# A change to a kernel

A Trainium2 kernel in raw Bass. Each change is traced through the code before it is run; then its result is given, and at the end why.

## The inputs

From the reference program:

~~~python
D_MODEL = 2048
BATCH = 1
SEQ = 256
DEPTH = 2
MIX_WIDTH = D_MODEL
EPS = 1e-6
LRU_WIDTH = MIX_WIDTH // 2
LRU_BLOCKS = 8
LRU_BLOCK_W = LRU_WIDTH // LRU_BLOCKS
CONV_W = 4
LRU_C = 8.0
MLSTM_WIDTH = MIX_WIDTH // 2
MLSTM_HEADS = 4
MLSTM_DV = MLSTM_WIDTH // MLSTM_HEADS
MLSTM_DK = MLSTM_DV // 2
MLSTM_QK = MLSTM_HEADS * MLSTM_DK
MLSTM_CHUNK = 128
AB_IN = 2 * LRU_WIDTH + 2 * MLSTM_QK + 2 * MLSTM_WIDTH + 2 * MLSTM_HEADS
SB_HEADS = 16
SB_HEAD_DIM = MIX_WIDTH // SB_HEADS
SB_BLOCK = 128
FFN_HIDDEN = ((8 * D_MODEL // 3 + 255) // 256) * 256
kernel_name = "hybrid_rglru_mlstm_stickbreaking_adaln"
_drawn_inputs = setup_inputs
def setup_inputs(seed: int = 0) -> dict:
    key = jax.random.key(seed)
    ks = jax.random.split(key, 24)
    f32 = jnp.float32
    ne, no = (DEPTH + 1) // 2, DEPTH // 2
    def nrm(k, shape, scale):
        return jax.random.normal(k, shape, f32) * scale
    u = jax.random.uniform(ks[13], (ne, LRU_WIDTH), f32, 0.9, 0.999)
    mlstm_gate_b = jnp.stack([nrm(ks[14], (ne, MLSTM_HEADS), 0.1),
                              jax.random.uniform(ks[15], (ne, MLSTM_HEADS), f32, 3.0, 6.0)], axis=1)
    return {
        "x": nrm(ks[0], (BATCH, SEQ, D_MODEL), 1.0),
        "c": nrm(ks[1], (BATCH, D_MODEL), 1.0),
        "ada_w": nrm(ks[2], (DEPTH, 2, D_MODEL, 3 * D_MODEL), 0.5 * D_MODEL ** -0.5),
        "ada_b": nrm(ks[3], (DEPTH, 2, 3 * D_MODEL), 0.02),
        "norm_g": 1.0 + nrm(ks[4], (DEPTH, 2, D_MODEL), 0.02),
        "final_g": 1.0 + nrm(ks[5], (D_MODEL,), 0.02),
        "ffn_w1": nrm(ks[6], (DEPTH, D_MODEL, FFN_HIDDEN), D_MODEL ** -0.5),
        "ffn_w3": nrm(ks[7], (DEPTH, D_MODEL, FFN_HIDDEN), D_MODEL ** -0.5),
        "ffn_w2": nrm(ks[8], (DEPTH, FFN_HIDDEN, D_MODEL), FFN_HIDDEN ** -0.5),
        "ab_w_in": nrm(ks[9], (ne, D_MODEL, AB_IN), D_MODEL ** -0.5),
        "ab_w_out": nrm(ks[10], (ne, MIX_WIDTH, D_MODEL), MIX_WIDTH ** -0.5),
        "lru_conv_w": nrm(ks[11], (ne, CONV_W, LRU_WIDTH), CONV_W ** -0.5),
        "lru_conv_b": nrm(ks[12], (ne, LRU_WIDTH), 0.02),
        "lru_gate_w": nrm(ks[16], (ne, 2, LRU_BLOCKS, LRU_BLOCK_W, LRU_BLOCK_W), LRU_BLOCK_W ** -0.5),
        "lru_gate_b": nrm(ks[17], (ne, 2, LRU_WIDTH), 0.02),
        "lru_lambda": jnp.log(u) - jnp.log1p(-u),
        "mlstm_gate_b": mlstm_gate_b,
        "mlstm_norm_g": 1.0 + nrm(ks[18], (ne, MLSTM_WIDTH), 0.02),
        "sb_w_qkv": nrm(ks[19], (no, D_MODEL, 3 * SB_HEADS * SB_HEAD_DIM), D_MODEL ** -0.5),
        "sb_w_out": nrm(ks[20], (no, SB_HEADS * SB_HEAD_DIM, D_MODEL), (SB_HEADS * SB_HEAD_DIM) ** -0.5),
    }
def setup_inputs(seed=0):
    import zlib
    import numpy as np
    out = dict(_drawn_inputs(seed))
    spreads = {}
    factors = {'norm_g': 4.498,
     'final_g': 7.544,
     'lru_conv_b': 8.0,
     'lru_gate_b': 8.0,
     'mlstm_norm_g': 27.36}
    for name, (base, spread) in spreads.items():
        noise = np.random.default_rng([zlib.crc32(name.encode()), seed]).standard_normal(out[name].shape)
        drawn = base * np.exp(spread * noise) if base else spread * noise
        out[name] = __import__('jax').numpy.asarray(drawn.astype(out[name].dtype))
    for name, factor in factors.items():
        out[name] = (out[name] * factor).astype(out[name].dtype)
    return out
~~~

## The kernel

This version passes the check below. Parts that the changes do not touch are left out, as marked.

~~~python
from contextlib import ExitStack
import concourse.bass as bass
from concourse import mybir
ALU = mybir.AluOpType
ACT = mybir.ActivationFunctionType
AX = mybir.AxisListType
F32 = mybir.dt.float32
F32R = mybir.dt.float32r
P = 128
T = 256
D = 2048
KT = D // P
# ... lines 13 to 21 left out
GROUPS = [16, 16, 12]
CH = 4
HALF = D // 2
HK = KT // 2
NEVER = -1e30
STRIPS, STRIP = 4, 32
CREDIT = 4
# ... lines 29 to 32 left out
QUAD = 4
# ... lines 34 to 47 left out
VARIANCE_AT, SPREAD_AT = 6, 10
QUARTER = D // 4
# ... lines 50 to 55 stand in the diff
FULL_PE = {0: [("gate_sums", None)], 1: [("gate_rows", None)], 3: [("head", 0)], 5: [("head", 1)], 7: [("head", 2)], 9: [("head", 3)],
           11: [("head", 4)], 12: [("lru", 0)], 13: [("head_roots", None)], 14: [("lru", 1)],
# ... lines 58 to 74 left out
def run_stream(eng, body, between):
    def bodies(first, count, kind, pair=0, units=0, q=0, i0=0):
        with eng.Fori(0, count) as i:
            body(i + first, kind, q, i + i0, i * (units // 2) + pair, units)
    def ffn(first, layer):
        up, down, gates, values = f"up{layer}", f"down{layer}", f"gates{layer}", f"values{layer}"
# ... lines 81 to 118 left out
        else:
# ... lines 120 to 122 left out
            body(b + UP[2], down + "short", 2, 0, 70, 2, turn=True)
            body(b + UP[2] + 1, down + "short", 2, 1, 71, 2)
            body(b + UP[2] + 2, down + "short", 2, 2, 0, 0)
            body(b + UP[2] + 3, down + "short", 2, 3, 0, 0, last=True)
    between("start", None)
    between("prologue", None)
    for j in range(6):
        body(IN0 + j, FULL[j // 2], 0, j % 2, 0, 0)
    body(OUT0, "out0", 0, 0, 37, 2, True)
    body(OUT0 + 1, "out0", 0, 1, 38, 2)
    body(OUT0 + 2, "out0", 0, 2, 39, 2)
    body(OUT0 + 3, "out0", 0, 3, 40, 0, last=True)
    between("norm", 1)
    ffn(FFN0, 0)
# ... lines 137 to 147 stand in the diff
    body(OUT1, "out1", 0, 0, 85, 2, True)
    bodies(OUT1 + 1, DOWN - 2, "out1", 86, 2, i0=1)
    body(OUT1 + DOWN - 1, "out1", 0, DOWN - 1, 0, 0, last=True)
# ... lines 151 to 154 left out
    return n + (s + 2) // CH, (s + 2) % CH
def units_at(s, units, kind=""):
# ... lines 157 to 164 stand in the diff
def splits_ahead(n, s, kind, units, raw_start):
    if kind in FULL:
# ... lines 167 to 178 left out
def token_down(kind):
    return kind[:5] == "down1"
def is_pair(kind):
    return kind[:5] == "gates" or kind[:6] == "values"
# ... lines 183 to 193 left out
    return fresh and kind in NORM_OF
def raw_start_next(units, last):
    return last and units >= 0
def bass_trunk(nc, xT, c_row, wts, ada, ada_b, norm_g, wgate, conv, lru_w, lru_b, lam, gate_b, mnorm_g, final_g, rows, out):
    with ExitStack() as ctx:
# ... lines 199 to 202 left out
        ps = ctx.enter_context(nc.psum_tensor("ps", [P, 8, 512], F32))
# ... lines 204 to 213 left out
        whigh = sb("whigh", [P, 4, HALF], F32R)
        wlow = sb("wlow", [P, 4, HALF], F32R)
# ... lines 216 to 219 left out
        work = sb("work", [P, 34, T])
# ... lines 221 to 252 left out
        names = """c_loaded c_spread norm_consts_loaded small_loaded lru_w_loaded stored
# ... lines 254 to 264 left out
            masks_ready strips_clear strip_pick_ready gates_summed gate_halves gate_rows forget_abs forget_exp forget_log
            decay_rows rows_written rows_spread rstd_written gate_cols gate_cols_read m_scores_raw m_weights m_masked m_scored m_products m_floor_ready m_den_abs m_normed
# ... lines 267 to 273 stand in the diff
        O, X, Y = (work[:, i:i + 8, :] for i in (8, 16, 24))
        GW, XC = lru_space[:, 0:8, :], lru_space[:, 8:16, :]
        def flat(ap):
            return ap.rearrange("p a t -> p (a t)")
        silu_gates = flat(work[:, 0:4, :]).rearrange("p (j n) -> p j n", j=2)
        hidden_tokens = flat(work[:, 4:8, :]).rearrange("p (j n) -> p j n", j=2)
        blocks_turned = flat(work[:, 8:12, :])
        hidden_landing = work[:, 28:32, :]
        def work_tile(i):
            return flat(work[:, bass.ds(i, 1), :])
        vtok = [flat(work[:, 16 + 4 * j:20 + 4 * j, :]) for j in range(2)]
        m_weight = flat(work[:, 24:27, :])[:, 0:T + P]
        m_score = flat(work[:, 24:27, :])[:, T + P:2 * (T + P)]
# ... lines 287 to 289 left out
            return head2_squares[:, :] if h == 2 else work[:, 30 + h, :]
# ... lines 291 to 296 stand in the diff
            return tuple(work_r[:, i + 3 * w:i + 3 * w + 3, :].rearrange("p a t -> p (a t)").rearrange("p (h n) -> p h n", h=2) for i in (28, 16))
        def s_tmp(w):
            return flat(work[:, 22 + 3 * w:25 + 3 * w, :]).rearrange("p (h n) -> p h n", h=2)
# ... lines 300 to 302 left out
        head_rstd = flat(mid_space[:, HM:HM + 2, :, :].rearrange("p a b t -> p (a b) t")).rearrange("p (h t) -> p h t", h=HM)
# ... lines 304 to 306 left out
        x_tokens = flat(work[:, 12:28, :]).rearrange("p (j n) -> p j n", j=2)
        gate_row = flat(x[:, 0:8, :])
        final_row = flat(x[:, 8:16, :])
        scaled_sum = flat(work[:, 28:32, :]).rearrange("p (j n) -> p j n", j=2)
# ... lines 311 to 364 left out
        def _(sp):
# ... lines 366 to 376 left out
            def full_body(n):
                for s in range(CH):
                    sp.wait_ge(S["halves_multiplied"], n * 8 + 2 * s + 2 + CREDIT)
# ... lines 380 to 386 left out
            def body(n, kind, q, i, pair, units, fresh=False, inner={}, last=False, turn=False, stage=None):
                if kind in FULL:
                    return full_body(n)
                for s in range(CH):
                    if units >= 0:
                        held = place_of(s, starts_raw(kind, fresh))
                        if starts_raw(kind, fresh) and held < 2:
                            sp.wait_ge(S["halves_multiplied"], n * 8 + 2 * held + 2 + CREDIT)
                        else:
                            sp.wait_ge(S["low_ready"], n * 8 + 2 * held + 2)
                        chunk = place_of(s, raw_start_next(units, last)) + CH + KT
                        sp.dma_start(raw[:, s, :], wts[bass.ds(n * CH + chunk, 1), :, :].rearrange("a p n -> p (a n)"))\
                          .then_inc(weight_loaded[s], 16)
                    for u in units_at(s, units, kind):
                        sp.wait_ge(S["unit_done"], pair * 2 + u + 1)
                        sp.dma_start(adaw[:, u % 2, :], ada[bass.ds(pair * 2 + u, 1), :, :].rearrange("a p n -> p (a n)"))\
                          .then_inc(ada_loaded[u % 2], 16)
# ... lines 404 to 437 left out
        def _(pool):
# ... lines 439 to 450 left out
            def squares(norm):
                done = 31 * (norm - 1)
                pool.wait_ge(S["variance_ready"], norm)
                pool.wait_ge(S["chunks_evicted"], LAST_UPDATE[norm] * CH + 1 + CREDIT)
                pool.memset(squares_sum, 0.0).then_inc(S["square_step"], 1)
                def squared(m):
                    xm = x[:, bass.ds(m, 1), :].rearrange("p a t -> p (a t)")
                    pool.wait_ge(S["chunks_evicted"], m + LAST_UPDATE[norm] * CH + 1 + CREDIT)
                    pool.wait_ge(S["square_step"], m * 2 + done + 1)
                    pool.tensor_tensor(square, xm, xm, ALU.mult).then_inc(S["square_step"], 1)
                with pool.Fori(0, KT - 1) as m:
                    squared(m)
                    pool.wait_ge(S["square_step"], m * 2 + done + 2)
                    pool.tensor_tensor(squares_sum, squares_sum, square, ALU.add).then_inc(S["square_step"], 1)
            def between(name, c):
# ... lines 466 to 473 left out
                elif name == "scores":
                    for w in range(2):
                        pool.wait_ge(S["s_softplus"], c * 2 + w + 1)
                        for h in range(2):
                            for block in (slice(0, P), slice(T, T + P)):
                                m = s_soft(w)[:, h, block]
                                pool.affine_select(out=m, in_=m, compare_op=ALU.is_gt, fill=0.0, base=0,
                                                   pattern=[[1, P]], channel_multiplier=-1).then_inc(S["s_masked"], 1)
# ... lines 482 to 489 left out
        def _(act):
# ... lines 491 to 502 left out
            def tokens_tile(norm, m):
                if m >= 12:
                    act.wait_ge(S["chunks_evicted"], LAST_UPDATE[norm] * CH + m + 1 + CREDIT)
                act.activation(tokens[:, m, 0:T], x[:, m, :], ACT.Copy, scale=slope[:, m:m + 1]).then_inc(S["tokens_ready"], 1)
            def full_body(n, kind, i):
                for s in range(CH):
# ... lines 509 to 515 left out
                    act.wait_ge(S["halves_multiplied"], n * 8 + 2 * s + 2 + CREDIT)
                    if kind == "o":
                        act.activation(O[:, m, :], chunk, ACT.Tanh, scale=0.5).then_inc(S["chunks_evicted"], 1)
# ... lines 519 to 526 left out
            def body(n, kind, q, i, pair, units, fresh=False, inner={}, last=False, turn=False, stage=None):
                if kind in FULL:
                    return full_body(n, kind, i)
                for s in range(CH):
                    if last and s == (2 if token_down(kind) else CH - 1):
# ... lines 532 to 534 left out
                    spare = last and token_down(kind)
                    if token_down(kind) and q == 0 and i == 0:
                        rows_stage(s)
                    if turn and s == 0 and not is_pair(kind):
                        tile, count = turned_quad(kind, q, i)
# ... lines 540 to 547 stand in the diff
                        act.activation(mid[:, tile:tile + QUAD, 0, :], hidden_landing, ACT.Copy).then_inc(S["hidden_high"], QUAD)
                    if kind[:5] == "gates" and s == 3:
                        tile, count = quad(kind, q, i)
                        act.wait_ge(S["halves_multiplied"], n * 8 + 8 + CREDIT)
                        act.wait_ge(S["chunks_evicted"], n * CH + CREDIT)
# ... lines 553 to 556 left out
                        act.sem_inc(S["chunks_evicted"], CH)
                    if raw_start_next(units, last):
                        norm = NORM_BEHIND[kind]
                        if s == 0:
                            act.wait_ge(S["slope_ready"], norm + KT)
                            act.wait_ge(S["chunks_evicted"], LAST_UPDATE[norm] * CH + 12 + CREDIT)
                            act.activation(tokens[:, :, T], mod_vec(3 * norm), ACT.Copy).then_inc(S["tokens_ready"], 1)
                        for m in TOKEN_TILES[s][0]:
                            tokens_tile(norm, m)
                    if kind in STORED and not (starts_raw(kind, fresh) and s < 2):
# ... lines 567 to 573 stand in the diff
                        if starts_raw(kind, fresh) and s == 1:
                            act.activation(work[:, 2, :], work[:, 0, :], ACT.Silu, bias=raw_col[:, 0:1]).then_inc(S["silu_ready"], 1)
                        else:
# ... lines 577 to 582 stand in the diff
                        for m in TOKEN_TILES[s][1]:
                            tokens_tile(norm, m)
                    for stage_ in inner.get(s, ()):
                        between(*stage_)
            def norm(i):
                act.wait_ge(S["chunks_evicted"], LAST_UPDATE[i] * CH + KT + CREDIT)
                act.activation(last_square, x[:, KT - 1, :], ACT.Square).then_inc(S["last_squared"], 1)
                act.wait_ge(S["variance_ready"], i + 1)
                act.activation(rstd[:, :], ps[:, 7, 0:2], ACT.Sqrt, scale=1.0 / D, bias=epsb[:, 0:1]).then_inc(S["std_ready"], 1)
                tokens_tile(i, KT - 1)
                for k in range(KT):
# ... lines 594 to 599 stand in the diff
                    act.wait_ge(S["hidden_ready"], turned_quad(kind, q, i)[1])
                for a, b in [(a, b) for a in range(4) for b in range(4)][first:behind]:
                    src = blocks_turned[32 * a:32 * a + 32, :].rearrange("f (j m c) -> f m j c", j=2, m=QUAD)[:, :, :, 32 * b:32 * b + 32]
                    dst = hidden_landing[32 * b:32 * b + 32, :, :].rearrange("f m (j t) -> f m j t", t=P)[:, :, :, 32 * a:32 * a + 32]
                    act.activation(dst, src, ACT.Copy).then_inc(S["blocks_moved"], 1)
# ... lines 605 to 613 left out
            def last_tokens():
                for j in range(2):
# ... lines 616 to 620 left out
                    for first, width in OUT_PARTS[:2]:
                        part = x_tokens[:, j, first:first + width]
                        act.activation(part, part, ACT.Copy, scale=rstd[:, j:j + 1]).then_inc(S["final_ready"], 1)
            def between(name, c):
                if name == "start":
                    act.sem_inc(S["high_ready"], OUT0 * 8)
# ... lines 627 to 630 left out
                elif name == "prologue":
# ... lines 632 to 640 left out
                    act.activation(tri_r[:, :], tri[:, :], ACT.Copy).then_inc(S["masks_ready"], 1)
                    act.activation(minus_r[:, :], minus[:, :], ACT.Copy).then_inc(S["masks_ready"], 1)
                    act.activation(ident_r[:, :], ident[:, :], ACT.Copy).then_inc(S["masks_ready"], 1)
                    act.activation(shut_r[:, :], shut[:, :], ACT.Copy).then_inc(S["masks_ready"], 1)
                    act.wait_ge(S["variance_ready"], 1)
                    act.activation(rstd_full, ps[:, 7, 0:T], ACT.Sqrt, scale=1.0 / D, bias=epsb[:, 0:1]).then_inc(S["std_ready"], 1)
                    for dst, src in ((wg[:, :, :], wgate), (convw[:, :, :], conv), (lrub[:, :, :], lru_b), (lamb[:, :], lam),
                                     (gb[:, :], gate_b), (mng[:, :], mnorm_g)):
                        act.dma_start(dst, src).then_inc(S["small_loaded"], 16)
# ... lines 650 to 653 left out
                    for b in range(4):
                        act.wait_ge(S["qk_summed"], b + 1)
                        act.activation(flat(work[:, 2 * b:2 * b + 2, :]), ps[:, b, :], ACT.Copy).then_inc(S["chunks_evicted"], 1)
                elif name == "gate_sums":
                    act.wait_ge(S["gates_summed"], 1)
                    act.wait_ge(S["strips_clear"], 1)
                    for j in range(STRIPS):
                        rows_j = slice(j * STRIP, j * STRIP + 2 * HM)
                        act.activation(gate_sum[rows_j, :], ps[rows_j, 4, 0:T], ACT.Copy).then_inc(S["gate_halves"], 1)
                elif name == "gate_rows":
                    act.dma_start(flat(GW), lru_w).then_inc(S["lru_w_loaded"], 16)
                    act.wait_ge(S["lam_abs"], 1)
                    act.activation(lamt[:, 1, :], lamt[:, 0, :], ACT.Exp, scale=-1.0).then_inc(S["lam_exp"], 1)
                    act.wait_ge(S["forget_abs"], 1)
                    act.activation(row(2), row(1), ACT.Exp, scale=-1.0).then_inc(S["forget_exp"], 1)
# ... lines 669 to 708 left out
                elif name == "mlstm_low":
                    for j in range(0, 8, 4):
                        act.wait_ge(S["m_out"], j + 4)
                        act.activation(mid[:, j:j + 4, 0, :], O[:, j:j + 4, :], ACT.Copy).then_inc(S["m_high"], 1)
                elif name == "lru":
                    act.wait_ge(S["lam_ready"], 1)
                    for n in (2 * c, 2 * c + 1):
# ... lines 716 to 718 left out
                        act.activation(r, r, ACT.Tanh, scale=0.5, bias=lrub[:, 0, n:n + 1]).then_inc(S["lru_tanh"], 1)
# ... lines 720 to 736 left out
                elif name == "scores":
# ... lines 738 to 743 left out
                    for w in range(2):
                        act.wait_ge(S["s_exp1"], c * 2 + w + 1)
                        act.activation(s_tmp(w), s_tmp(w), ACT.Ln, bias=ones[:, 0:1]).then_inc(S["s_log"], 1)
                elif name == "soft_parts":
                    for w in range(2):
                        act.wait_ge(S["s_masked"], (c * 2 + w) * 4 + 4)
                        act.activation(s_parts(w)[0], s_soft(w), ACT.Copy).then_inc(S["s_soft_high"], 1)
                elif name in ("sums", "last_sums"):
                    for w in range(2):
                        act.wait_ge(S["s_logits"], c * 2 + w + 1)
                        act.activation(s_tmp(w), ps[:, 4 + 2 * w:6 + 2 * w, 0:T + P], ACT.Exp).then_inc(S["s_probs"], 1)
                elif name in ("values", "last_values"):
                    for w in range(2):
                        act.wait_ge(S["s_out"], c * 2 + w + 1)
                        act.activation(mid[:, bass.ds(c * 4 + 2 * w, 2), 0, :],
                                       ps[:, 4 + 2 * w, :].rearrange("p (h t) -> p h t", h=2), ACT.Copy).then_inc(S["s_high"], 1)
            run_stream(act, body, between)
        @block.vector
        def _(dve):
# ... lines 763 to 772 left out
            def add_unit(place, u, first):
                if u == 0 and first is not None:
                    dve.wait_ge(S["mod_added"], first)
                dve.tensor_tensor_reduce(out=place, in0=place, in1=cact[:, :], scale=1.0, scalar=0.0, op0=ALU.mult,
                                         op1=ALU.add, accum_out=dots[:, u:u + 1]).then_inc(S["unit_done"], 1)
            def add_to_mod(first, units):
                dve.wait_ge(S["unit_done"], first + units + 2)
                columns = mod[:, bass.ds(first, units)]
                dve.tensor_tensor(columns, columns, dots[:, 0:units], ALU.add).then_inc(S["mod_added"], units)
# ... lines 782 to 787 left out
            def sum_halves(dst, s):
                dve.tensor_reduce(dst, halves_sum(s), AX.X, ALU.add).then_inc(S["chunks_evicted"], 1)
            def update_x(n, s, kind, q, i):
# ... lines 791 to 797 left out
                dve.scalar_tensor_tensor(tmp, ps[:, s, 0:T], gate, xm, ALU.mult, ALU.add).then_inc(S["half_added"], 1)
                dve.wait_ge(S["half_added"], count + 1)
                dve.scalar_tensor_tensor(xm, ps[:, s, T:2 * T], gate, tmp, ALU.mult, ALU.add).then_inc(S["chunks_evicted"], 1)
# ... lines 801 to 819 left out
            def body(n, kind, q, i, pair, units, fresh=False, inner={}, last=False, turn=False, stage=None):
                if kind in FULL:
                    return full_body(n, kind)
                for s in range(CH):
# ... lines 824 to 838 left out
                    if not is_pair(kind) and not token_down(kind):
                        dve.wait_ge(S["halves_multiplied"], n * 8 + 2 * s + 2 + CREDIT)
                    if kind[:6] == "values" and s == 3:
                        tile, count = quad(kind, q, i)
                        dve.wait_ge(S["halves_multiplied"], n * 8 + 8 + CREDIT)
# ... lines 844 to 848 left out
                        dve.wait_ge(S["chunks_evicted"], n * CH + CREDIT)
                        dve.sem_inc(S["chunks_evicted"], CH)
                    elif is_pair(kind) or last and token_down(kind):
                        pass
                    elif token_down(kind):
                        if s < 2:
                            dve.wait_ge(S["chunks_evicted"], n * CH + s + CREDIT)
                            dve.sem_inc(S["chunks_evicted"], 1)
                        elif s == 3 and not (q == 2 and i == 2):
                            token_update(n, q, i)
                    elif kind in STORED:
                        first, tiles, number, numbers, factor = STORED[kind]
                        dst = work_tile(i * tiles + (first + s))
                        if raw_start and s < 2:
                            rescaled(NORM_OF[kind], dst, s)
                            dve.wait_ge(S["raw_scaled"], 2 * (NORM_OF[kind] - 1) + s + 1)
# ... lines 865 to 879 stand in the diff
                            if raw_start and s == 0:
                                rescaled(NORM_OF[kind], work[:, 0, :], 0)
                                dve.wait_ge(S["raw_scaled"], 2 * (NORM_OF[kind] - 1) + 1)
                                dve.sem_inc(S["chunks_evicted"], 1)
                            else:
                                sum_halves(work[:, j, :], s)
                        else:
# ... lines 887 to 889 left out
                            if raw_start and s == 1:
                                rescaled(NORM_OF[kind], work[:, 4, :], 1)
                                dve.wait_ge(S["raw_scaled"], 2 * (NORM_OF[kind] - 1) + 2)
                                dve.sem_inc(S["chunks_evicted"], 1)
# ... lines 894 to 896 left out
                            else:
                                sum_halves(work[:, 4 + j, :], s)
                                dve.wait_ge(S["silu_ready"], count + 1)
                                dve.wait_ge(S["chunks_evicted"], n * CH + s + 1 + CREDIT)
# ... lines 901 to 912 left out
                    if kind[:6] == "values" and s == 3 and i < PAIRS[q] - 1:
# ... lines 914 to 916 left out
                        dve.transpose(blocks_turned, flat(work[:, 4:8, :])).then_inc(S["blocks_ready"], 1)
# ... lines 918 to 937 left out
            def x_stage(first):
                for a, b in [(a, b) for a in range(4) for b in range(4)][first:first + 2]:
                    src = x[32 * a:32 * a + 32, :, :].rearrange("p k (j t) -> p k j t", j=2)[:, :, :, 32 * b:32 * b + 32]
                    dst = x_tokens[32 * b:32 * b + 32, :, :].rearrange("p j (k f) -> p k j f", f=P)[:, :, :, 32 * a:32 * a + 32]
                    dve.transpose(dst, src).then_inc(S["x_turned"], 1)
            def token_bank(i):
                return i % 2 * 2
            def scale_tokens(i, j):
                def blocks(ap):
                    return ap.rearrange("t (m p) -> t m p", p=P)
                gates = gate_row.rearrange("t (p m) -> t m p", m=KT)[:, 4 * i:4 * i + 4, :]
                dve.tensor_tensor(blocks(scaled_sum[:, j, :]), blocks(ps[:, token_bank(i) + j, :]), gates, ALU.mult)\
                   .then_inc(S["token_scaled"], 1)
            def add_tokens(q, i, j):
                dve.wait_ge(S["token_scaled"], 2 * (q * DOWN + i) + j + 1)
                part = x_tokens[:, j, quarter(i)]
                dve.tensor_tensor(part, part, scaled_sum[:, j, :], ALU.add).then_inc(S["token_added"], 1)
            def token_update(n, q, i):
                dve.wait_ge(S["gate_spread"], 16)
                dve.wait_ge(S["x_turned"], 4 * 4)
                dve.wait_ge(S["halves_multiplied"], n * 8 + 8 + CREDIT)
# ... lines 959 to 961 left out
                dve.sem_inc(S["chunks_evicted"], 2)
# ... lines 963 to 978 left out
            def last_tokens():
                for j in range(2):
# ... lines 981 to 985 left out
                    dve.tensor_reduce(rstd[:, j:j + 1], square_sums[:, j, :], AX.X, ALU.add).then_inc(S["last_summed"], 1)
# ... lines 987 to 1047 left out
            def between(name, c):
# ... lines 1049 to 1185 left out
                elif name == "lru_out":
                    dve.wait_ge(S["chunks_evicted"], (IN0 + 4) * CH + c + 1 + CREDIT)
# ... lines 1188 to 1193 left out
                elif name == "scores":
                    for w in range(2):
                        z = ps[:, 4 + 2 * w:6 + 2 * w, 0:T + P]
                        dve.wait_ge(S["s_log"], c * 2 + w + 1)
                        dve.scalar_tensor_tensor(s_soft(w), z, 0.0, s_tmp(w), ALU.max, ALU.add).then_inc(S["s_softplus"], 1)
                elif name == "soft_parts":
                    for w in range(2):
                        high, low = s_parts(w)
                        dve.wait_ge(S["s_soft_high"], c * 2 + w + 1)
                        dve.tensor_tensor(low, s_soft(w), high.bitcast(F32), ALU.subtract).then_inc(S["s_soft_low"], 1)
# ... lines 1204 to 1211 left out
        def _(pe):
            def fresh_half(n, kind):
                src = mid if kind[:3] == "out" else hn
                pe.wait_ge(S["chunks_evicted"], n * CH + 2)
                pe.wait_ge(S["low_ready"], n * 8 + 3)
                for kk in range(KT):
                    if kk == HK:
                        pe.wait_ge(S["low_ready"], n * 8 + 4)
                    if kind == "out0":
                        if kk == 0:
                            pe.wait_ge(S["lru_in"], LT)
                        pe.wait_ge(S["mixer_low"], kk // 4 + 1 if kk < 8 else kk - 8 + 3)
                    elif kind == "out1":
# ... lines 1225 to 1228 left out
                        pe.wait_ge(S["s_low"], kk // 2 + 1 + 2)
                    w = slice(kk % HK * P, kk % HK * P + P)
                    for s in range(2):
                        half = 2 * s + kk // HK
# ... lines 1233 to 1272 left out
            def token_products(src, kk, j, bank_, half, k, final, spare=False):
                tok = slice(j * P, j * P + P)
                high, low = split_place(half, HALF, spare)
                w = slice(k * 512, k * 512 + 512)
                for first, a, b in ((kk == 0, 0, high), (False, 0, low), (False, 1, high)):
                    ins = pe.matmul(ps[:, bank_, :], src[:, kk, a, tok], b[:, w], start=first, stop=kk == final and a == 1,
                                    skip_group_check=True)
                return ins
            def tokens_body(n, kind, q, i, turn, inner, last, stage):
# ... lines 1282 to 1299 stand in the diff
                                ins = token_products(mid if down else hn, kk, j, first_bank + j, (2 * s + h) % 4, k, 3 * CH - 1 if short else KT - 1)
                        ins.then_inc(S["halves_multiplied"], 1)
                        if turn and s == 0 and h == 0 and down:
                            turn_quad(kind, q, i)
                    for stage_ in inner.get(s, ()):
# ... lines 1305 to 1314 left out
            def start_tile(k):
# ... lines 1316 to 1328 left out
                        ins.then_inc(S["v_summed"], 1)
# ... lines 1330 to 1336 stand in the diff
                if starts_raw(kind, fresh):
                    raw_pair(n, kind)
                elif fresh:
                    fresh_half(n, kind)
                src = mid if kind[:3] in ("out", "dow") else hn
                kts = GROUPS[2] if "short" in kind else KT
                turn_behind = kts - QUAD - 5
                for s in range(2 if fresh else 0, CH):
# ... lines 1345 to 1351 stand in the diff
                        awaits_tokens = starts_raw(kind, fresh) and s == 2
                        for k in range(min(HK, kts - h * HK)):
                            kk = h * HK + k
                            if awaits_tokens:
                                pe.wait_ge(S["hn_ready"], KT * (NORM_OF[kind] - 1) + kk + 1)
                            if kind[:4] == "down":
                                if kk >= kts - 4 or kk % 4 == 0:
                                    first = q * GROUPS[0] + int(kind[4]) * FT
# ... lines 1360 to 1371 stand in the diff
                        ins.then_inc(S["halves_multiplied"], 1)
                    for stage_ in inner.get(s, ()):
                        between(*stage_)
# ... lines 1375 to 1391 left out
            def between(name, c):
                if name == "start":
                    pe.sem_inc(S["halves_multiplied"], CREDIT)
# ... lines 1395 to 1425 left out
                elif name == "head":
# ... lines 1427 to 1429 left out
                    if c == 0:
# ... lines 1431 to 1435 left out
                        pe.wait_ge(S["chunks_evicted"], CREDIT)
# ... lines 1437 to 1463 left out
                elif name == "lru":
                    pe.wait_ge(S["lru_w_loaded"], 16)
                    gw = flat(GW).rearrange("p (g n e) -> p g n e", g=2, n=LT)
# ... lines 1467 to 1470 left out
                    for n in (2 * c, 2 * c + 1):
                        pe.wait_ge(S["conv_ready"], n + 1)
                        for g, gate in enumerate(lru_gates(n)):
                            ins = pe.matmul(gate, gw[:, g, n, :], XC[:, n, :], start=True, stop=True)
                        ins.then_inc(S["lru_gates_ready"], 1)
# ... lines 1476 to 1481 stand in the diff
                            pe.matmul(ps[:, 4 + h, 0:T], k[:, 0:P], q, start=True, stop=False, skip_group_check=True)
                            ins = pe.matmul(ps[:, 4 + h, T:T + P], k[:, P:T], q[:, P:T], start=False, stop=False,
                                            skip_group_check=True)
                        ins.then_inc(S["s_scores"], 1)
                elif name == "sums":
                    for w in range(2):
                        pe.wait_ge(S["s_soft_low"], c * 2 + w + 1)
# ... lines 1489 to 1496 left out
                        ins.then_inc(S["s_logits"], 1)
                elif name == "values":
                    pe.wait_ge(S["chunks_evicted"], (c * 3 + (IN1 + 3)) * CH + CREDIT)
                    for w in range(2):
                        pe.wait_ge(S["s_probs"], c * 2 + w + 1)
                        for h in range(2):
                            dst = ps[:, 4 + 2 * w, h * T:h * T + T]
# ... lines 1504 to 1510 left out
def kernel(x, c, ada_w, ada_b, norm_g, final_g, ffn_w1, ffn_w3, ffn_w2, ab_w_in, ab_w_out, lru_conv_w, lru_conv_b,
# ... lines 1512 to 1515 left out
    def chunks(w):
# ... lines 1517 to 1525 left out
    def token_chunks(w):
# ... lines 1527 to 1531 left out
    def put_ffn(layer):
        first = 0
        for n in GROUPS:
# ... lines 1535 to 1537 left out
            put(np.stack([chunks(w1[layer][:, lead]), chunks(w3[layer][:, lead])], axis=1).reshape(2 * plain, P, D))
            for m in range(first + plain, first + n, 4):
                for w in (w1, w3):
                    put(token_chunks(w[layer][:, m * P:m * P + 512]))
            put(chunks(w2[layer][cols]) if layer == 0 else token_downs(w2[layer][cols]))
            first += n
    put(w_in[:, 2048:4096].reshape(KT, P, D))
    put(chunks(w_in[:, 4096:5120]))
    put(chunks(w_in[:, :2048]))
    w_out = np.asarray(ab_w_out)[0]
    put(chunks(np.concatenate([w_out[1024:], w_out[:1024]])))
# ... lines 1549 to 1555 stand in the diff
    def cols(a, lead):
        a = np.asarray(a).reshape(lead, -1, P)
# ... lines 1558 to 1585 left out
~~~

## The check

Each version is built for the chip and then run in the instruction-level simulator with its race detector on. The run must end, and the outputs must be finite and agree with the reference within bounds. A version can fail by a data race, a semaphore race, a deadlock, NaN or inf, wrong values, a read of memory that it has not written, or a refusal by the build. The simulator fills memory that was never written with NaN and refuses most reads of bytes that still belong to an earlier tile.

## Change 1, to the kernel above

~~~diff
--- before.py
+++ after.py
@@ -50,6 +50,7 @@
 OUT_PARTS = [(0, 768), (768, 768), (3 * QUARTER, QUARTER)]
 X_TURN = {("gates", 0): 0, ("gates", 2): 2, ("values", 1): 4}
 UPDATES = {"out0": 0, "down0": KT, "out1": KT * 4}
+ATTENTION = ("vs", "qtok", "ktok")
 STORED = {"q": (0, 0, 0, 8, float(DH) ** -0.5), "k": (4, 0, 4, 8, 1.0)}
 FULL = ("o", "x_branch", "y_branch")
 FULL_UNITS = (2, 2, 2, 2, 2, 3, 1, 2, 1, 2, 2, 2, 1, 1, 1, 1, 1, 2, 2, 2, 2, 2, 2, 2)
@@ -137,11 +138,11 @@
     between("norm", 2)
     body(IN1, "q", 0, 0, 72, 2, True)
     body(IN1 + 1, "k", 0, 0, 73, 4)
-    with eng.Fori(0, 3) as g:
+    for g in range(3):
         b = g * 3 + (IN1 + 2)
         body(b, "vs", 0, g, g * 3 + 75, 2, inner={1: [("scores", g)]})
-        body(b + 1, "q", 0, g + 1, g * 3 + 76, 2, inner={0: [("soft_parts", g)], 1: [("sums", g)]})
-        body(b + 2, "k", 0, g + 1, g * 3 + 77, 2, inner={1: [("values", g)]})
+        body(b + 1, "qtok", 0, g + 1, g * 3 + 76, 2, inner={0: [("soft_parts", g)], 1: [("sums", g)]})
+        body(b + 2, "ktok", 0, g + 1, g * 3 + 77, 2, inner={1: [("values", g)]})
     body(IN1 + 11, "vs", 0, 3, 84, 2, inner={1: [("scores", 3)], 3: [("soft_parts", 3)]})
     between("last_sums", 3)
     between("last_values", 3)
@@ -157,8 +158,10 @@
     if kind[:6] == "values":
         return [s // 2] if units and s % 2 == 0 else []
     return range(s * units // CH, (s + 1) * units // CH)
-def bank(kind, s):
-    return (s + 2) % CH if kind == "k" else s
+def attention_bank(kind, g):
+    return 2 * ((g + (kind == "ktok")) % 2)
+def turned_before_scores(g):
+    return 2 * 16 * g
 def full_units(slot):
     first = EARLY + sum(FULL_UNITS[:slot])
     return range(first, first + FULL_UNITS[slot])
@@ -267,7 +270,7 @@
             m_squared m_square_summed m_meansq m_roots m_rstd_rows m_rstd_spread m_gated m_out m_high
             conv_tap conv_ready lru_gates_ready lru_tanh lru_decay lru_a_ready lru_in_gated lru_root_in
             lru_roots lru_in lru_state lru_out lru_high mixer_low
-                        s_scores s_abs s_exp1 s_log s_softplus s_masked s_soft_high s_soft_low s_logits s_probs
+                        s_turned s_scores s_abs s_exp1 s_log s_softplus s_masked s_soft_high s_soft_low s_logits s_probs
             s_out s_high s_low dve_chain pool_chain""".split()
         S = {n: sem(n) for n in names}
         x_loaded = [sem(f"x_loaded{q}") for q in range(4)]
@@ -291,6 +294,7 @@
         def lru_gates(n):
             return ps[:, 6 + n % 2, 0:T], ps[:, 6 + n % 2, T:2 * T]
         s_vtok = flat(work[:, 12:16, :]).rearrange("p (j n) -> p j n", j=2)
+        s_blocks = flat(work[:, 8:12, :]).rearrange("p (j n) -> p j n", j=2)
         def s_soft(w):
             return flat(work[:, 16 + 3 * w:19 + 3 * w, :]).rearrange("p (h n) -> p h n", h=2)
         def s_parts(w):
@@ -540,8 +544,12 @@
                         for b in range(2):
                             act.wait_ge(S["hidden_turned"], turned_before(kind, q) + 2 * b + 2)
                             act.activation(mid[:, bass.ds(tile + 2 * b, 2), 0, :], turned_tiles(b), ACT.Copy).then_inc(S["hidden_high"], 2)
+                    if kind == "vs" and i and s == 0:
+                        turn_heads("k", n - 1, i, 0)
                     if ahead:
                         split(*chunk, 0, spare=spare)
+                    if kind == "vs" and i and s == 0:
+                        turn_heads("k", n - 1, i, 8)
                     if kind[:6] == "values" and i and s == 0:
                         tile, count = turned_quad(kind, q, i)
                         act.wait_ge(S["blocks_moved"], 16 * quads_sent(kind, q, i))
@@ -567,7 +575,7 @@
                         first, tiles, number, numbers, factor = STORED[kind]
                         act.wait_ge(S["halves_multiplied"], n * 8 + 2 * s + 2 + CREDIT)
                         dst = work_tile(i * tiles + (first + s))
-                        act.activation(dst, ps[:, bank(kind, s), T:2 * T], ACT.Copy, scale=factor)\
+                        act.activation(dst, ps[:, s, T:2 * T], ACT.Copy, scale=factor)\
                            .then_inc(S["half_stored"], 1)
                     if kind[:2] == "up" and s % 2:
                         act.wait_ge(S["chunks_evicted"], n * CH + s + CREDIT)
@@ -577,6 +585,8 @@
                             act.activation(work[:, 2 + s // 2, :], work[:, s // 2, :], ACT.Silu).then_inc(S["silu_ready"], 1)
                     if ahead:
                         split(*chunk, 1, second_width(kind, s, i), spare)
+                    if kind == "ktok" and s in (0, 2):
+                        turn_heads("q", n - 1, i, 4 * s)
                     if kind[:5] == "gates" and i and s in MOVES:
                         move_blocks(kind, q, i, *MOVES[s])
                     if raw_start_next(units, last):
@@ -594,6 +604,13 @@
                     act.wait_ge(S["scaled_ready"], 4 * (i - 1) + k // 4 + 1)
                     act.activation(hn[:, k, 0, :], normed(k // 4)[:, k % 4, :], ACT.Identity, bias=mod_vec(3 * i)[:, k:k + 1])\
                        .then_inc(S["hn_high_ready"], 1)
+            def turn_heads(which, n, g, first):
+                first_tile, tiles, number, numbers, factor = STORED[which]
+                act.wait_ge(S["chunks_evicted"], n * CH + CH + CREDIT)
+                for a, b in [(a, b) for a in range(4) for b in range(4)][first:first + 8]:
+                    src = s_blocks[32 * a:32 * a + 32, :, :].rearrange("f j (m c) -> f m j c", c=P)[:, :, :, 32 * b:32 * b + 32]
+                    dst = work[32 * b:32 * b + 32, first_tile:first_tile + 4, :].rearrange("f m (j t) -> f m j t", t=P)[:, :, :, 32 * a:32 * a + 32]
+                    act.activation(dst, src, ACT.Copy, scale=factor).then_inc(S["s_turned"], 1)
             def move_blocks(kind, q, i, first, behind):
                 if first == 0:
                     act.wait_ge(S["blocks_ready"], quads_sent(kind, q, i))
@@ -865,15 +882,24 @@
                             dve.tensor_scalar(dst, dst, raw_col[:, s:s + 1], factor, ALU.add, ALU.mult).then_inc(S["chunks_evicted"], 1)
                         else:
                             dve.wait_ge(S["half_stored"], i * numbers + (number + s + 1) - 2)
-                            dve.scalar_tensor_tensor(dst, ps[:, bank(kind, s), 0:T], factor, dst, ALU.mult, ALU.add)\
+                            dve.scalar_tensor_tensor(dst, ps[:, s, 0:T], factor, dst, ALU.mult, ALU.add)\
                                .then_inc(S["chunks_evicted"], 1)
+                    elif kind in ("qtok", "ktok"):
+                        if s < 2:
+                            dve.wait_ge(S["chunks_evicted"], n * CH + s + CREDIT)
+                            dve.sem_inc(S["chunks_evicted"], 1)
+                        elif s == 3:
+                            if i > 1 or kind == "ktok":
+                                dve.wait_ge(S["s_turned"], turned_before_scores(i - 1) + (16 if kind == "ktok" else 0))
+                            for j in range(2):
+                                dve.transpose(s_blocks[:, j, :], ps[:, attention_bank(kind, i) + j, :]).then_inc(S["chunks_evicted"], 1)
                     elif kind == "vs":
                         if s < 2:
                             dve.wait_ge(S["chunks_evicted"], n * CH + s + CREDIT)
                             dve.sem_inc(S["chunks_evicted"], 1)
                         elif s == 3:
                             for j in range(2):
-                                dve.tensor_copy(s_vtok[:, j, :], ps[:, 2 + j, :]).then_inc(S["chunks_evicted"], 1)
+                                dve.tensor_copy(s_vtok[:, j, :], ps[:, attention_bank(kind, i) + j, :]).then_inc(S["chunks_evicted"], 1)
                     elif kind[:2] == "up":
                         j = s // 2
                         if s % 2 == 0:
@@ -1282,18 +1308,18 @@
                 if last:
                     return last_tokens_body(n, q, i)
                 down, short = token_down(kind), "short" in kind
-                first_bank = i % 2 * 2 if down else 0 if kind[:5] == "gates" else 2
+                first_bank = attention_bank(kind, i) if kind in ATTENTION else i % 2 * 2 if down else 0 if kind[:5] == "gates" else 2
                 for s in range(CH):
                     for h in range(2):
                         pe.wait_ge(S["low_ready"], n * 8 + 2 * s + h + 1)
-                        if s == 0 and h == 0 and kind != "vs":
+                        if s == 0 and h == 0 and not (kind == "vs" and i == 0):
                             pe.wait_ge(S["chunks_evicted"], n * CH + (2 if kind[:5] == "gates" and not turn else 0))
                         for k in range(2 - h if short else 2):
                             kk = 3 * s + 2 * h + k if short else 4 * s + 2 * h + k
                             if down and i == 0:
                                 pe.wait_ge(S["hidden_ready"], q * GROUPS[0] + FT + kk + 1)
                         for j in range(2):
-                            if s == 0 and h == 0 and kind == "vs":
+                            if s == 0 and h == 0 and kind == "vs" and i == 0:
                                 pe.wait_ge(S["chunks_evicted"], n * CH + 1 + j)
                             for k in range(2 - h if short else 2):
                                 kk = 3 * s + 2 * h + k if short else 4 * s + 2 * h + k
@@ -1330,7 +1356,7 @@
                 if k < KT - 1:
                     ins.then_inc(S["start_done"], 1)
             def body(n, kind, q, i, pair, units, fresh=False, inner={}, last=False, turn=False, stage=None):
-                if kind == "vs" or is_pair(kind) or token_down(kind):
+                if kind in ATTENTION or is_pair(kind) or token_down(kind):
                     return tokens_body(n, kind, q, i, turn, inner, last, stage)
                 if kind in FULL:
                     return full_body(n)
@@ -1345,7 +1371,7 @@
                     if turn:
                         pe.wait_ge(S["chunks_evicted"], n * CH + (CH if s >= 2 else 0))
                     else:
-                        pe.wait_ge(S["chunks_evicted"], n * CH + (min(s + 3, CH) if kind == "k" else s + 1))
+                        pe.wait_ge(S["chunks_evicted"], n * CH + s + 1)
                     for h in range(2):
                         pe.wait_ge(S["low_ready"], n * 8 + 2 * s + h + 1)
                         half = (2 * s + h) % 4
@@ -1360,12 +1386,12 @@
                                     pe.wait_ge(S["hidden_ready"], first + (kk + 1 if kk >= kts - 4 else kk + 4))
                             w = slice(k * P, k * P + P)
                             if k % 2:
-                                pe.matmul(ps[:, bank(kind, s), T:2 * T], wlow[:, half, w], src[:, kk, 0, :], start=False, stop=False,
+                                pe.matmul(ps[:, s, T:2 * T], wlow[:, half, w], src[:, kk, 0, :], start=False, stop=False,
                                           skip_group_check=True)
-                            ins = pe.matmul(ps[:, bank(kind, s), :], whigh[:, half, w], src[:, kk, :, :], start=kk == 0, stop=kk == kts - 1,
+                            ins = pe.matmul(ps[:, s, :], whigh[:, half, w], src[:, kk, :, :], start=kk == 0, stop=kk == kts - 1,
                                             skip_group_check=True)
                             if k % 2 == 0:
-                                pe.matmul(ps[:, bank(kind, s), T:2 * T], wlow[:, half, w], src[:, kk, 0, :], start=False, stop=False,
+                                pe.matmul(ps[:, s, T:2 * T], wlow[:, half, w], src[:, kk, 0, :], start=False, stop=False,
                                           skip_group_check=True)
                             if turn and s == 0 and kk == turn_behind:
                                 turn_quad(kind, q, i)
@@ -1476,6 +1502,8 @@
                 elif name == "scores":
                     pe.wait_ge(S["chunks_evicted"], (c * 3 + (IN1 + 2)) * CH + CREDIT)
                     pe.wait_ge(S["s_low"], c * 2 + 2)
+                    if c:
+                        pe.wait_ge(S["s_turned"], turned_before_scores(c))
                     for w in range(2):
                         for h in (2 * w, 2 * w + 1):
                             q, k = work[:, h, :], work[:, 4 + h, :]
@@ -1549,7 +1577,7 @@
     put_ffn(0)
     qkv = np.asarray(sb_w_qkv)[0]
     for g in range(4):
-        for j, layout in enumerate((chunks, chunks, token_chunks)):
+        for j, layout in enumerate((token_chunks if g else chunks, token_chunks if g else chunks, token_chunks)):
             put(layout(qkv[:, j * D + g * 512:j * D + g * 512 + 512]))
     put(chunks(np.asarray(sb_w_out)[0]))
     put_ffn(1)
~~~

### Trace

1. Hunks in order.
 - `ATTENTION` is added.
 - The `Fori` over g becomes a Python `range(3)`, and kinds "q"/"k" for groups 1 to 3 become "qtok"/"ktok".
 - `bank` is removed; `attention_bank` and `turned_before_scores` (32g) are added.
 - Semaphore `s_turned` and view `s_blocks` (work tiles 8 to 11) are added.
 - ACT: `turn_heads` is called in vs (k) and ktok (q), and the stored copy reads `ps[:, s]`.
 - DVE: a qtok/ktok branch transposes PSUM into `s_blocks`; the vs copies read the new banks.
 - PE: first bank, start waits, k's bank wait, and scores' wait on `s_turned`.
 - Host: `token_chunks` for q and k of g>0.

2. PSUM banks by hand. "k" of group 0 now uses bank s and waits for `n * CH + s + 1`. With CREDIT 4 that means chunk s of the preceding q body is evicted, which is bank s. vs 0 takes bank 2*(0%2)=0, so banks 0 and 1, and waits `n * CH + 1 + j`: k's chunk j, bank j, has left. The sequence then runs qtok1 2,3; ktok1 0,1; vs1 2,3; qtok2 0,1; ktok2 2,3; vs2 0,1; qtok3 2,3; ktok3 0,1; vs3 2,3.

3. Is a bank pair free when rewritten? From qtok1 on, PE waits `chunks_evicted >= n * CH`, equal to (n-1)*CH+CREDIT: every body through n-2 is evicted. Each pair in the list was last used two bodies back (qtok1 follows k's chunks 2 and 3, also body n-2). DVE reads the other pair meanwhile, so no engines share a bank. The wait closes it.

4. Leaving attention: OUT1 is fresh. `fresh_half` waits `n * CH + 2`. Banks 0 and 1 were ktok3's, body n-2, so they are out. s=2 waits n*CH+3 and s=3 waits n*CH+4, which are vs3's copies of bank 2 and bank 3 in that order, since DVE's increments go 1, 1 by `sem_inc`, then one per copy. Clean.

5. Eviction counts for qtok/ktok: s=0 and s=1 each add 1 after waiting for `n * CH + s + CREDIT`; s=3 adds two through the transposes. Total 4 per body, as CH requires. Before s=3 DVE has waited `halves_multiplied >= n*8+8+CREDIT`, so all 16 k-tiles are accumulated in both banks.

6. Index check of the turning. The DVE transpose works on 32×32 blocks, so `s_blocks[32a+f, j, 32u+t]` holds token 128j+32a+t, feature 32u+f. ACT's source takes partitions 32a.., m, j and columns 32b.. inside c=128, so u=4m+b. The destination is partition 32b+f, tile first+m, column 128j+32a+t. That is feature 128m+32b+f at that token: the transposed layout scores reads as `work[:, h, :]` and `work[:, 4 + h, :]`. Sixteen (a, b) pairs cover everything, in halves 0–7 and 8–15 (`first:first + 8`; for q `4 * s` gives 0 and 8). Scales come from `STORED`: DH**-0.5 for q, 1.0 for k. Values agree.

7. Operand legality: the transpose has one fp32 PSUM input, output to SBUF; the Trainium skill allows VectorE to read PSUM and describes 32×32 blocks. ACT moving between partition quadrants has the same form as `move_blocks`, with four-dimensional access patterns of the same shape. Tokens as PE output partitions, 128 by 512 fp32, fill exactly one bank.

8. Is `s_blocks` overwritten too soon? qtok1 has no wait and no earlier attention user. ktok1 waits s_turned >= 0+16: q1 is turned. qtok2 waits 32: k1 too. ktok2 waits 48, qtok3 64, ktok3 80. ACT increments in order 16 (q), 16 (k) per group, on one strict FIFO queue, so each threshold means all reads of the previous contents have completed. The first write follows older users of tiles 8 to 11 (FFN 0's `blocks_turned`) through the later norm, hn and matmul chain; `normed`'s placement is left out, but its readers feed hn, which PE has awaited ahead of that write.

9. Are q/k tiles overwritten while scores still reads them? q turning for group i starts in ktok i; before it, ACT ran `soft_parts` i-1 waiting `s_masked` (i-1)*8+8, which follows softplus, log and exp of both w, hence all score matmuls of group i-1. k turning is later still. PE scores c waits `s_turned >= 32c` plus `chunks_evicted`: at c=1, 32 is q1 and k1 complete; at c=3, 96. Group 0 tiles come from DVE, covered by the eviction wait. Reads see finished data.

10. Deadlock question. ACT at ktok s=0 splits its chunk, then waits for qtok's eviction. That needs PE finishing qtok, whose weights were split earlier, and for i>1 DVE's wait on k turning that ACT issued in the earlier vs. At vs s=0, ACT waits for ktok evicted before splitting the chunk two chunks ahead, which PE needs only at vs s=2; ktok s=3 on DVE needs s_turned from ktok s=0 and s=2, already issued. The chunk for vs s=1 was split in ktok s=3, so DVE's own low part at that slot has its high part. PE scores sits after vs s=1 and both turning calls precede ACT's own scores stage. No cycle among printed waits; the left-out split bodies keep their two-chunk lead.

11. Python ints replacing loop registers: the old tail already called `scores` with 3 and bodies with ints, so `bass.ds` and waits take them. Body numbers, `pair` and unit counts are unchanged.

12. Host layout: four chunks per 512-column block for either function, since vs used `token_chunks` under the same body spacing; the body numbers hold. Columns g*512 map to heads m by 128, matching step 6. hn's low half is ready, as q and k of group 0 already consumed `src[:, kk, :, :]`. `token_products` adds high·high, high·low and low·high, keeping the precision of the former path.

13. Other kind tests: `STORED` lookups skip qtok/ktok, so no `half_stored` increments occur for them, and the remaining waits with i=0 keep their numbers. `token_down`, `is_pair` and `starts_raw` (fresh False) are false. `second_width` is left out and not judged. Every printed use of `bank` is replaced.

14. Weighing: no fault found. The riskiest new access is DVE rewriting `s_blocks` while ACT still copies out of it, closed by `dve.wait_ge(S["s_turned"], turned_before_scores(i - 1) + (16 if kind == "ktok" else 0))`. The residual risk is in left-out lines (splits, semaphore budget). The forecast is a pass.

Verdict before the run: it passes the check (chance of passing: 82 in 100).

### Result

The version passed the check. It also gave the right result on a Trainium2 chip.

## Why change 1 passed

A near version failed with a data race:

~~~text
PsumBankConflict: PSUM bank conflict (core 0): DVE READ(ps) and the earlier PE WRITE(ps) both use PSUM bank 0, partitions 0-31, and nothing orders them: the earlier instruction is PE instruction #5127 and engine DVE is only synchronized with PE instructions through #5109.
Prior Instruction I-13733 :  PE Matmult out=[dt.float32@ps_set:[[4096, 128], [1, 512]]] in=[dt.float32r@whigh_set+1536:[[4096, 128], [1, 512]], dt.float32r@hn_set+1792:[[8192, 128], [1, 128]]] start_tensor_calc=False stop_tensor_calc=False tile_size=(128, 128) tile_position=(0, 0) 
[cut]
~~~

From that version to this one:

~~~diff
--- before.py
+++ after.py
@@ -160,5 +160,5 @@
     return range(s * units // CH, (s + 1) * units // CH)
 def attention_bank(kind, g):
-    return 2 * ((g + (kind == "qtok")) % 2)
+    return 2 * ((g + (kind == "ktok")) % 2)
 def turned_before_scores(g):
     return 2 * 16 * g
~~~

The token bodies most easily break at their PSUM banks. For a "qtok" or "ktok" body, PE waits once for `n * CH`, which with `CREDIT = 4` equals (n-1)*CH+CREDIT: bodies through n-2 are evicted. Body n-1 may still be unread, so neighbouring bodies must use different pairs. With `2 * ((g + (kind == "ktok")) % 2)` the pairs start at 0, 2, 0, 2, 0, 2, 0, 2, 0, 2 from "vs" of group 0 to "vs" of group 3. That alternation keeps it right.

The near version tested "qtok" instead, giving 0, 0, 2, 2, 2, 0, 0, 0, 2, 2. "qtok" 1 could then write banks 0 and 1 while DVE still copied "vs" 0 out. The message fits: DVE is synchronized only through #5109. Read as elements, `hn_set+1792` is kk=3, a=1, j=0, and `whigh_set+1536` is half 1, k=1: the 18th product of a token body, and 5109+18=5127. The pair of bodies is likely "vs" 0 and "qtok" 1, since the message does not name them.

The wait arithmetic comes from the code; the message supplies the missing order. The Trainium skill's PSUM page makes two engines in one bank and quadrant at once a hardware error. The near version on a chip: not run.

The trace in hindsight. The forecast was right. Steps 2 and 3 decided it: step 2 wrote out the alternating pairs, and step 3 showed that `n * CH` covers only bodies through n-2, which is exactly where the near version broke. Step 14 ranked the `s_blocks` rewrite as riskiest; that access is closed by its own `s_turned` wait, with thresholds 16, 32, 48, 64, 80 as step 8 counted. Step 8 rested on left-out lines for the earlier users of tiles 8 to 11, step 9 for the wait that ties the exponentials to the score matmuls, and step 10 for the full split bodies. The passing check settles those doubts for the simulator; the reported right result on a chip is separate evidence.

To carry over. When bodies of new kinds share PSUM banks and the start wait covers only bodies through n-2, list the bank pair of every body in issue order and check that no two neighbours share one.
